# A change to a kernel

A Trainium2 kernel in Tile. Each change is traced through the code before it is run; then its result is given, and at the end why.

## The inputs

From the reference program:

~~~python
D_MODEL = 1024
BATCH = 1
SEQ = 256
DEPTH = 1
N_MIXERS = 4
NORM_EPS = 1e-6
GLA_HEADS = 4
GLA_DK = D_MODEL // 2
GLA_DV = D_MODEL
GLA_RANK = 16
GLA_TAU = 16.0
GLA_CHUNK = 64
GLA_IN = 2 * GLA_DK + 2 * GLA_DV + GLA_RANK
RWKV_HEAD = 64
RWKV_HEADS = D_MODEL // RWKV_HEAD
RWKV_DECAY_RANK = 64
RWKV_A_RANK = 64
RWKV_GATE_RANK = 128
RWKV_GN_EPS = 64e-5
RWKV_SHIFT_MIXES = 6
SB_HEADS = 16
SB_HEAD_DIM = D_MODEL // SB_HEADS
SB_BLOCK = 128
ML_HEADS = 4
ML_DK = D_MODEL // 2
ML_DV = D_MODEL
ML_CHUNK = 64
ML_IN = 2 * ML_DK + 2 * ML_DV + 2 * ML_HEADS
FFN_DIM = 2816
CONV_WIDTH = 3
ATT_HEADS = 8
ATT_HEAD_DIM = 128
KV_LATENT = 256
IDX_HEADS = 8
IDX_DIM = 64
TOPK_MAX = 256
Q_BLOCK = 128
ATT_SCALE = ATT_HEAD_DIM ** -0.5
INDEX_SCALE = (IDX_HEADS ** -0.5) * (IDX_DIM ** -0.5)
DN_HEADS = 8
DN_DK = 128
DN_DV = 128
CONV_WIDTH_2 = 4
CHUNK = 64
N_GROUPS = 4
EXPERTS_PER_GROUP = 8
N_EXPERTS = N_GROUPS * EXPERTS_PER_GROUP
EXPERT_TOPK = 2
EXPERT_FF = 512
MOE_BLOCK = 128
def setup_inputs(seed=0):
    out = dict(first_inputs(seed))
    for name, value in second_inputs(seed + 1).items():
        if name != "x":
            out[name + "_2"] = value
    return out
def setup_inputs(seed=0):
    import zlib
    import numpy as np
    out = dict(_drawn_inputs(seed))
    spreads = {}
    factors = {'l0_gla_out_norm': 2.958,
     'l0_norm2': 2.858,
     'l0_ffn_conv_b': 2.822,
     'b_ada_2': 3.515,
     'kv_norm_g_2': 7.494,
     'dn_norm_g_2': 31.643}
    for name, (base, spread) in spreads.items():
        noise = np.random.default_rng([zlib.crc32(name.encode()), seed]).standard_normal(out[name].shape)
        drawn = base * np.exp(spread * noise) if base else spread * noise
        out[name] = jnp.asarray(drawn.astype(out[name].dtype))
    for name, factor in factors.items():
        out[name] = (out[name] * factor).astype(out[name].dtype)
    return out
~~~

## The kernel

This version passes the check below. Parts that the changes do not touch are left out, as marked.

~~~python
import itertools
from contextlib import ExitStack
import numpy as np
import concourse.bass as bass
import concourse.tile as tile
from concourse import mybir
F32 = mybir.dt.float32
F32R = mybir.dt.float32r
I32 = mybir.dt.int32
AF = mybir.ActivationFunctionType
ALU = mybir.AluOpType
AX = mybir.AxisListType.X
PSUM = bass.MemoryType.PSUM
DRAM = bass.MemoryType.DRAM
T, D = 256, 1024
FF = 2816
NE = 32
CAP = 64
NRAW, NHI, NLO = 6, 4, 4
N_WO, N_UP, DN_ADA = 5, 4, range(18)
BIG = 1e30
ALPHA = float(2.0 ** 0.25)
ATT_SCALE = 128.0 ** -0.5
IDX_SCALE = (8.0 ** -0.5) * (64.0 ** -0.5)
C_COLS = {}
# ... lines 26 to 28 left out
    same = (s // 64) == (t // 64)
# ... lines 30 to 44 left out
    for tb in range(2):
# ... lines 46 to 56 left out
CONST = constants()
N_KEEP = C_COLS["u16"][0]
V_SIZES = [("gcw", 66), ("ucw", 66), ("gcb", 22), ("ucb", 22), ("cvw", 96), ("c", 8), ("bada", 48), ("fn", 8), ("lg", 8),
           ("lb", 8)]
V_COLS = {}
# ... lines 62 to 65 left out
V_N = _o
R_NAMES = ["norm1", "out_norm", "norm2", "ln_g1", "ln_b1"]
R_N = len(R_NAMES) * 1024
S_SIZES = [("kvg", 256), ("dng", 128), ("alog", 8), ("dtb", 8)]
S_COLS = {}
# ... lines 71 to 74 left out
S_N = _o
def build(tc, I, out, dbg=None):
    nc = tc.nc
    with ExitStack() as ctx:
        _build(ctx, tc, nc, I, out, dbg or {})
def _build(ctx, tc, nc, I, out, dbg):
    pe, act, dve, pool = nc.tensor, nc.scalar, nc.vector, nc.gpsimd
    keep = ctx.enter_context(tc.tile_pool(name="keep", bufs=1))
    wp = ctx.enter_context(tc.tile_pool(name="wp", bufs=3))
    resp = ctx.enter_context(tc.tile_pool(name="resp", bufs=2))
    xsp = ctx.enter_context(tc.tile_pool(name="xsp", bufs=1))
    smp = ctx.enter_context(tc.tile_pool(name="smp", bufs=4))
    pm = ctx.enter_context(tc.tile_pool(name="pm", bufs=4, space=PSUM))
    ps = ctx.enter_context(tc.tile_pool(name="ps", bufs=4, space=PSUM))
    dp = ctx.enter_context(tc.tile_pool(name="dp", bufs=1, space=DRAM))
    def tap(name, ap):
        if name in dbg:
            nc.sync.dma_start(out=dbg[name], in_=ap)
    def bank(pool_=None, name="bank"):
        p = ps if pool_ is None else pool_
        return p.tile([128, 512], F32, tag="b", name=name)
    xres = resp.tile([128, 2, 1024], F32, tag="res", name="xres")
    cst = keep.tile([128, N_KEEP], F32, name="cst")
    rstk = ExitStack()
    rp = rstk.enter_context(tc.tile_pool(name="early", bufs=1, side="right", reuse_waits="tile"))
    cst2 = rp.tile([128, CONST.shape[1] - N_KEEP], F32, name="cst2")
    junks = ExitStack()
    junkp = junks.enter_context(tc.tile_pool(name="junkp", bufs=2, side="right", reuse_waits="tile"))
    adas = ExitStack()
    adap = adas.enter_context(tc.tile_pool(name="ada", bufs=1))
    gla = ExitStack()
    gp = gla.enter_context(tc.tile_pool(reuse_waits="tile", name="gla", bufs=1))
    def g4(shape, name):
        return gp.tile([128] + list(shape), F32, tag="g4", name=name, bufs=8)
# ... lines 109 to 113 left out
    mhalf = keep.tile([128, 32], F32, name="mhalf")
    pool.memset(mhalf, -0.5)
    vec = rp.tile([128, V_N], F32, name="vec")
    svec = rp.tile([128, S_N], F32, name="svec")
    def C(n):
        o, s = C_COLS[n]
        return cst[:, o:o + s] if o < N_KEEP else cst2[:, o - N_KEEP:o - N_KEEP + s]
    def V(n):
        o, s = V_COLS[n]
        return vec[:, o:o + s]
    def SV(n):
        o, s = S_COLS[n]
        return svec[:, o:o + s]
    ident = C("ident")
    def row(n, pl, eng=None, **kw):
        r = pl.tile([128, 1024], F32, name="row_" + n, **kw)
        i = R_NAMES.index(n)
        (eng or pool).dma_start(out=r, in_=I["rows"][i * 1024:(i + 1) * 1024].partition_broadcast(128))
        return r
    lo_last, hi_last = [None], [None]
    pins = []
    def wload(src, kn, cn):
        raw = wp.tile([128, kn, cn], F32, tag="raw", name="raw", bufs=NRAW)
        nc.sync.dma_start(out=raw, in_=src)
        lo = wp.tile([128, kn, cn], F32R, tag="lo", name="wlo", bufs=NLO)
        hi = wp.tile([128, kn, cn], F32R, tag="hi", name="whi", bufs=NHI)
        with ExitStack() as st:
            if pins:
                for i in pins.pop(0):
                    st.enter_context(tc.issue_after(i))
            hi_last[0] = act.activation(out=hi, in_=raw, func=AF.Copy).ins
            lo_last[0] = dve.tensor_tensor(out=lo, in0=raw, in1=hi.bitcast(F32), op=ALU.subtract).ins
        return hi, lo
    def kslice(w, k0, kn, c0, cn):
        return w[k0 * 128:(k0 + kn) * 128, c0:c0 + cn].rearrange("(k p) n -> p k n", p=128)
    mm_last = [None]
    def mm3(o, ah, al, bh, bl, start, stop, **kw):
        pe.matmul(o, lhsT=ah, rhs=bh, start=start, stop=False, **kw)
        pe.matmul(o, lhsT=ah, rhs=bl, start=False, stop=False, **kw)
        mm_last[0] = pe.matmul(o, lhsT=al, rhs=bh, start=False, stop=stop, **kw).ins
    def linB_(xs, w, c0, ncols, sink):
        xh, xl = xs
        for ct in range(-(-ncols // 256)):
# ... lines 157 to 167 left out
    def linA_(xs, w, K, c0, sink, head=1, tail=1, fine=1):
        xh, xl = xs
        KT = K // 128
        for ct in range(2):
            p = [bank(pm) for _ in range(2)]
            def part(tb, k0, kn, hi, lo, cs=slice(0, 512)):
                ts = slice(tb * 128, (tb + 1) * 128)
                for k in range(kn):
                    kk = k0 + k
                    mm3(p[tb][:, cs], xh[:, kk, ts], xl[:, kk, ts], hi[:, k, cs], lo[:, k, cs], kk == 0, kk == KT - 1, skip_group_check=fine > 1)
# ... lines 178 to 197 left out
    def turns(*gens):
        gens = list(gens)
        while gens:
            for g in list(gens):
                try:
                    next(g)
                    yield
                except StopIteration:
                    gens.remove(g)
    def run(*gens):
        for _ in turns(*gens):
            pass
    def linA(*a, **k):
        run(linA_(*a, **k))
    def linB(*a, **k):
        run(linB_(*a, **k))
    def xtile(slot, dt=F32, name="xt", shape=(8, 256)):
        return xsp.tile([128] + list(shape), dt, tag=f"x{slot}", name=name)
    def split_pair(h, l):
        return xtile(h, F32R, "xh"), xtile(l, F32R, "xl")
    def tsplit_block(src, tb, xs, scale=1.0):
        xh, xl = xs
        for kq in range(2):
# ... lines 221 to 232 left out
    def rsqrt(ms, eps, n):
        a = smp.tile([128, n], F32, tag="rs_a", name="rs_a")
        r = smp.tile([128, n], F32, tag="rs_r", name="rs_r")
        dve.tensor_scalar(out=a, in0=ms, scalar1=eps, scalar2=None, op0=ALU.add)
        pool.tensor_tensor(out=r, in0=a, in1=mhalf[:, :n], op=ALU.pow)
        return r
    def junk():
        return junkp.tile([128, 516], F32, tag="junk", name="junk")
    def rms_stat(src, n, scale):
        if n <= 512:
            ms = smp.tile([128, 1], F32, tag="ms", name="ms")
            act.activation(out=junk()[:, :n], in_=src, func=AF.Square, scale=scale, accum_out=ms)
            return rsqrt(ms, 1e-6, 1)
        m2 = smp.tile([128, 2], F32, tag="ms2", name="ms2")
        for i in range(2):
            half_stat(m2, i, src[:, i * 512:(i + 1) * 512])
        return half_rms(m2)
    def half_stat(m2, i, src):
        act.activation(out=junk()[:, :512], in_=src, func=AF.Square, scale=1 / 32.0, accum_out=m2[:, i:i + 1])
    def half_rms(m2):
        a = smp.tile([128, 1], F32, tag="rs_a1", name="rs_a1")
        r = smp.tile([128, 1], F32, tag="rs_r1", name="rs_r1")
        dve.scalar_tensor_tensor(out=a, in0=m2[:, 0:1], scalar=1e-6, in1=m2[:, 1:2], op0=ALU.add, op1=ALU.add)
        pow_last[0] = pool.tensor_tensor(out=r, in0=a, in1=mhalf[:, :1], op=ALU.pow).ins
        return r
    xs1 = split_pair(0, 1)
    def norm_split(src, g, tmp, tb, xs, r):
        for c in range(2):
            cs = slice(c * 512, (c + 1) * 512)
            dve.scalar_tensor_tensor(out=tmp[:, cs], in0=src[:, cs], scalar=r, in1=g[c], op0=ALU.mult, op1=ALU.mult)
        return tsplit_block(tmp, tb, xs)
    n1h = n1[:, 0:512], n1[:, 512:1024]
    va = gp.tile([128, 2, 1024], F32, name="va")
    def sink_v(ct, tb, p):
        act.activation(out=va[:, tb, ct * 512:(ct + 1) * 512], in_=p, func=AF.Copy)
    gv = linA_(xs1, I["l0_gla_w_in"], 1024, 1024, sink_v, head=2)
    r1 = rms_stat(xres[:, 0], 1024, 1 / 32.0), rms_stat(xres[:, 1], 1024, 1 / 32.0)
    for tb in range(2):
# ... lines 271 to 278 left out
    condT = adap.tile([128, 8], F32, name="condT")
    ada_acc = {}
    modT = adap.tile([128, 6, 8], F32, name="modT")
    def ada(m, kk):
        raw = wp.tile([128, 1024], F32, tag="raw", name="raw_a", bufs=NRAW)
        nc.sync.dma_start(out=raw, in_=I["w_ada_2"][0][kk * 128:(kk + 1) * 128, m * 1024:(m + 1) * 1024])
        if kk == 0:
            ada_acc[m] = adap.tile([128, 1024], F32, tag="ada", name="ada_acc")
        acc = ada_acc[m]
        with tc.issue_after(lo_last[0]):
# ... lines 289 to 291 left out
            else:
                dve.scalar_tensor_tensor(out=acc, in0=raw, scalar=cs, in1=acc, op0=ALU.mult, op1=ALU.add)
        if kk == 7:
            for jq in range(2):
                p = bank()
                pv = p.rearrange("p (j t) -> p j t", j=4)
                for j in range(4):
                    jj = jq * 4 + j
                    pe.transpose(pv[:, j], acc[:, jj * 128:(jj + 1) * 128], ident)
                jv = junk()[:, :512].rearrange("p (j t) -> p j t", j=4)
                for j in range(4):
# ... lines 303 to 306 left out
    def adas_():
        while ada_todo:
            ada(*ada_todo.pop(0))
            yield
    ada_gen = adas_()
    def ada_with(g):
        for _ in g:
            next(ada_gen, None)
            yield
    rowscr = dp.tile([9, 1024], F32, name="rowscr")
    ro = adap.tile([128, 9, 8], F32, name="ro")
    gbt = keep.tile([128, 2, 8], F32, name="gbt")
    sh1_, sc1_, gt1_, sh2_, sc2_, gt2_ = (modT[:, m] for m in range(6))
    def rows_out(n0, n):
        p = bank()
        pe.transpose(p[0:n * 8, 0:128], ro[:, n0:n0 + n].rearrange("p n j -> p (n j)"), ident)
        oT = adap.tile([n * 8, 128], F32, name=f"oT{n0}")
        dve.tensor_copy(out=oT, in_=p[0:n * 8, 0:128])
        pool.dma_start(out=rowscr[n0:n0 + n].rearrange("n (j c) -> (n j) c", j=8), in_=oT)
    def rows_a():
        dve.scalar_tensor_tensor(out=ro[:, 0], in0=sc1_, scalar=1.0, in1=V("fn"), op0=ALU.add, op1=ALU.mult)
        dve.tensor_scalar(out=ro[:, 1], in0=V("fn"), scalar1=ALPHA, scalar2=None, op0=ALU.mult)
        dve.tensor_copy(out=ro[:, 2], in_=sh1_)
        rows_out(0, 3)
    def rows_b():
        dve.tensor_scalar(out=ro[:, 3], in0=gt1_, scalar1=1.0, scalar2=None, op0=ALU.add)
        dve.tensor_scalar(out=ro[:, 4], in0=gt2_, scalar1=1.0, scalar2=None, op0=ALU.add)
        dve.scalar_tensor_tensor(out=ro[:, 5], in0=sc2_, scalar=1.0, in1=V("lg"), op0=ALU.add, op1=ALU.mult)
        dve.scalar_tensor_tensor(out=ro[:, 6], in0=sc2_, scalar=1.0, in1=V("lb"), op0=ALU.add, op1=ALU.mult)
        dve.tensor_tensor(out=ro[:, 6], in0=ro[:, 6], in1=sh2_, op=ALU.add)
        dve.tensor_scalar(out=ro[:, 7], in0=V("lg"), scalar1=ALPHA, scalar2=None, op0=ALU.mult)
        dve.tensor_scalar(out=ro[:, 8], in0=V("lb"), scalar1=ALPHA, scalar2=None, op0=ALU.mult)
        dve.tensor_copy(out=gbt, in_=ro[:, 5:7])
        rows_out(3, 6)
    def spread(src, n, ct):
        p = bank()
        for j in range(4):
            r = n * 8 + ct * 4 + j
            pe.matmul(p[:, j * 128:(j + 1) * 128], lhsT=ident[0:src.shape[0], r:r + 1].to_broadcast([src.shape[0], 128]), rhs=src, start=True, stop=True)
        return p
    def spread_to(out, src, n):
        for ct in range(2):
            act.activation(out=out[:, ct * 512:(ct + 1) * 512], in_=spread(src, n, ct), func=AF.Copy)
        return out
    def scrow(src, name, pl, **kw):
        r = pl.tile([128, 1024], F32, name=name, **kw)
        pool.dma_start(out=r, in_=src.partition_broadcast(128))
        return r
    with gla:
        w = I["l0_gla_w_in"]
        wup = gp.tile([17, 512], F32, name="wup")
        with tc.issue_after(pow_last[0]):
            pool.dma_start(out=wup, in_=I["wup"])
            onorm = row("out_norm", gp)
        al = gp.tile([32, 256], F32, name="al")
# ... lines 362 to 364 left out
        def sink_q(ct, p):
            act.activation(out=qT[:, ct * 2:ct * 2 + 2], in_=p, func=AF.Copy, scale=128.0 ** -0.5)
        def sink_k(ct, p):
            act.activation(out=kT[:, ct * 2:ct * 2 + 2], in_=p, func=AF.Copy)
        def sink_r(ct, tb, p):
            s = slice(ct * 512, (ct + 1) * 512)
            g = gp.tile([128, 512], F32, tag="gr", name="gr", bufs=2)
            act.activation(out=g, in_=p, func=AF.Silu)
            dve.tensor_tensor(out=og[tb][:, s], in0=og[tb][:, s], in1=g, op=ALU.mult)
        run(gv)
        with tc.issue_after(hi_last[0]):
            act.activation(out=condT, in_=V("c"), func=AF.Silu)
        linB(xs1, I["wal"], 0, 128, lambda ct, p: dve.tensor_copy(out=al[0:16], in_=p[0:16, 0]))
        la = g4([2, 512], "la")
        a = g4([2, 512], "la_a")
        pl = [bank() for _ in range(2)]
        for tb in range(2):
# ... lines 382 to 385 left out
        for tb in range(2):
# ... lines 387 to 415 left out
        for tb in range(2):
# ... lines 417 to 427 left out
        S = [None] * 4
        msq = [smp.tile([128, 4], F32, tag="gms", name="gms", bufs=2) for _ in range(2)]
        og = []
        for tb in range(2):
            og.append(g4([1024], "og"))
            for h in range(4):
# ... lines 434 to 437 left out
                for half in range(2):
# ... lines 439 to 443 left out
                    if n < 3:
                        sp = bank()[:, 0:256]
                        pe.matmul(sp, lhsT=ket[rs, tb, h], rhs=va[rs, tb, vs], start=True, stop=True)
                        sn = gp.tile([128, 256], F32, tag=f"S{h}", name=f"S{h}", bufs=2)
# ... lines 448 to 457 left out
        for tb in range(2):
            tsplit_block(og[tb], tb, xs2)
    x1 = resp.tile([128, 2, 1024], F32, tag="res", name="x1")
    def sink_res(xin, xout, m2, more=None):
        def f(ct, tb, p):
            s = slice(ct * 512, (ct + 1) * 512)
            dve.tensor_tensor(out=xout[:, tb, s], in0=p, in1=xin[:, tb, s], op=ALU.add)
            half_stat(m2[tb], ct, xout[:, tb, s])
            if more:
                more(tb, s)
        return f
    def ms2s():
        return [smp.tile([128, 2], F32, tag="ms2", name="ms2") for _ in range(2)]
# ... lines 471 to 475 left out
    scr = [[dp.tile([8 * 16512], F32, name=f"scr{i}{hg}") for hg in range(2)] for i in range(2)]
    xs3 = split_pair(0, 1)
    hst = ExitStack()
    hp_ = hst.enter_context(tc.tile_pool(reuse_waits="tile", name="hrow", bufs=1))
    with tc.tile_pool(reuse_waits="tile", name="ffn", bufs=2) as fp:
# ... lines 481 to 483 left out
        for tb in range(2):
            ia, iv = norm_split(x1[:, tb], n2h, fp.tile([128, 1024], F32, tag="xn", name="xn2"), tb, xs3, r2[tb])
# ... lines 486 to 492 left out
        hh = fp.tile([128, 22, 256], F32R, name="hh", bufs=1)
        hl = fp.tile([128, 22, 256], F32R, name="hl", bufs=1)
# ... lines 495 to 500 left out
        def conv(p, c, ch, cw, cb, o):
            wv = V(cw).rearrange("p (j c) -> p j c", j=3)
            act.activation(out=o, in_=p[:, c], func=AF.Identity, scale=wv[:, 2, ch:ch + 1], bias=V(cb)[:, ch:ch + 1])
            dve.scalar_tensor_tensor(out=o[:, 1:], in0=p[:, c, :255], scalar=wv[:, 1, ch:ch + 1], in1=o[:, 1:],
                                     op0=ALU.mult, op1=ALU.add)
            dve.scalar_tensor_tensor(out=o[:, 2:], in0=p[:, c, :254], scalar=wv[:, 0, ch:ch + 1], in1=o[:, 2:],
                                     op0=ALU.mult, op1=ALU.add)
        for i in range(11):
            gu = {}
            def sink(nm, cw, cb):
                def f(ct, p):
                    o = fp.tile([128, 2, 256], F32, tag=nm, name=nm)
                    for c in range(2):
                        conv(p, c, i * 2 + c, cw, cb, o[:, c])
                    gu[nm] = o
                return f
# ... lines 517 to 525 left out
        xp = resp.tile([128, 2, 1024], F32, tag="res", name="xp")
        h1 = [fp.tile([128, 1024], F32, tag="xn", name=f"h1{i}") for i in range(2)]
        m2xp = ms2s()
        def scaled(tb, s):
            dve.tensor_tensor(out=h1[tb][:, s], in0=xp[:, tb, s], in1=sc1[:, s], op=ALU.mult)
# ... lines 531 to 544 left out
        for tb in range(2):
# ... lines 546 to 553 left out
    def sink_z(ct, tb, p):
        zv = ytok[tb].rearrange("p (h t) -> p h t", h=8)[:, ct * 4:ct * 4 + 4]
        act.activation(out=zv, in_=h4(p), func=AF.Silu)
        pool.tensor_tensor(out=zv, in0=zv, in1=SV("dng")[:, None, :].to_broadcast([128, 4, 128]), op=ALU.mult)
# ... lines 558 to 562 left out
        for tb in range(2):
# ... lines 564 to 568 left out
    dst = dstk.enter_context(tc.tile_pool(reuse_waits="tile", name="second", bufs=1))
    dnk = ExitStack()
    dnp = dnk.enter_context(tc.tile_pool(reuse_waits="tile", name="dn", bufs=1))
    sbc = ExitStack()
    sb = sbc.enter_context(tc.tile_pool(reuse_waits="tile", name="idx", bufs=1))
    def q4(shape=(128, 4, 256), name="q4", bufs=1):
        return sb.tile(list(shape), F32, tag=name, name=name, bufs=bufs)
    cqk = [dst.tile([128, 8, 256], F32, tag="cq", name="cqk0")]
    ytok = [dnp.tile([128, 1024], F32, name=f"ytok{i}") for i in range(2)]
    bc4 = lambda ap: ap[:, :, None].to_broadcast([128, 4, 128])
    mg = resp.tile([128, 2, 1024], F32, tag="res", name="mg")
    g1_ = dst.tile([128, 2, 1024], F32, name="g1_")
    def sink_g(t):
        def f(ct, tb, p):
            act.activation(out=t[:, tb, ct * 512:(ct + 1) * 512], in_=p, func=AF.Tanh, scale=0.5)
        return f
    def sink_b(t, fin):
        def f(ct, tb, p):
            g = t[:, tb, ct * 512:(ct + 1) * 512]
            dve.scalar_tensor_tensor(out=g, in0=g, scalar=1.0, in1=p, op0=ALU.add, op1=ALU.mult)
            if fin:
                dve.tensor_tensor(out=g, in0=g, in1=g1_[:, tb, ct * 512:(ct + 1) * 512], op=ALU.add)
        return f
    kidx = sb.tile([128, 256], F32, name="kidx")
    smT = sb.tile([128, 256], F32, name="smT")
    def sink_sm(ct, p):
        act.activation(out=kidx[0:64], in_=p[0:64, 0], func=AF.Copy)
        act.activation(out=smT[64:96], in_=p[64:96, 0], func=AF.Copy)
    linB(xsh, I["wsm"], 0, 128, sink_sm)
    pool.dma_start(out=kidx[64:128], in_=kidx[0:64])
    smt = sb.tile([128, 2, 24], F32, name="smt")
    p = bank()
    for tb in range(2):
# ... lines 602 to 607 left out
        hi, lo = wload(kslice(w, k0, 4, 1024, 256), 4, 256)
        for tb in range(2):
# ... lines 610 to 613 left out
    for tb in range(2):
        r = rms_stat(pv[:, tb], 256, 1 / 16.0)
        dve.scalar_tensor_tensor(out=kv[:, tb], in0=pv[:, tb], scalar=r, in1=SV("kvg"), op0=ALU.mult, op1=ALU.mult)
    kvh = dst.tile([128, 2, 256], F32R, name="kvh")
    kvl = dst.tile([128, 2, 256], F32R, name="kvl")
# ... lines 619 to 621 left out
        for tb in range(2):
# ... lines 623 to 627 left out
    wi = sb.tile([128, 2, 8], F32, name="wi")
    dve.tensor_scalar(out=wi, in0=smt[:, :, 0:8], scalar1=IDX_SCALE, scalar2=None, op0=ALU.mult)
    mb = []
    for tb in range(2):
        Sk = 128 * (tb + 1)
        acc = sb.tile([128, 256], F32, tag="iacc", name="iacc", bufs=2)
        for h in range(8):
# ... lines 635 to 637 left out
            rl = sb.tile([128, 256], F32, tag="rl", name="rl", bufs=3)
# ... lines 639 to 645 left out
        v0 = sb.tile([128, 256], F32, tag="tkv", name="tkv", bufs=2)
        v1 = sb.tile([128, 256], F32, tag="tkv", name="tkw", bufs=2)
# ... lines 648 to 651 left out
        for it in range(8):
            m8 = sb.tile([128, 8], F32, tag="m8", name="m8", bufs=2)
            dve.max(out=m8, in_=v0[:, :Sk])
            dve.match_replace(out=v0[:, :Sk], in_to_replace=m8, in_values=v0[:, :Sk], imm_value=-3e38)
        m = dst.tile([128, 256], F32, tag="mb", name="mb", bufs=2)
# ... lines 657 to 659 left out
    cqk.append(xtile(0, name="cqk1"))
    cvs = xtile(1, name="cvs")
    def dn_conv(hg, *others):
        cv = {"q": cqk[hg][:, 0:4], "k": cqk[hg][:, 4:8], "v": cvs[:, hg * 4:hg * 4 + 4]}
        ssq = smp.tile([128, 2, 2, 4], F32, tag="ssq", name="ssq", bufs=2)
        convs = []
        for i, (nm, base) in enumerate((("q", 0), ("k", 8), ("v", 16))):
# ... lines 667 to 691 left out
        def allc():
            for g in convs:
                yield from g
        return cv, ssq, turns(allc(), *others)
    def s16(name, n=8):
        return dst.tile([128, 2, n], F32, name=name)
    b8 = lambda ap: ap[:, None, :].to_broadcast([128, 2, 8])
    av, bv = smt[:, :, 8:16], smt[:, :, 16:24]
    za = sb.tile([128, 2, 8], F32, name="za")
    zb = sb.tile([128, 2, 8], F32, name="zb")
# ... lines 702 to 707 left out
    ea = sb.tile([128, 8], F32, name="ea")
# ... lines 709 to 711 left out
    be = s16("be")
# ... lines 713 to 715 left out
    GG = s16("GG", 16)
    p = bank()
    pv = p[:, 0:32].rearrange("p (t c) -> p t c", t=2)
    for tb in range(2):
# ... lines 720 to 722 left out
    G, GL = GG[:, :, 0:8], GG[:, :, 8:16]
# ... lines 724 to 728 left out
    wr = sb.tile([128, 8, 36], F32, name="wr")
    pool.dma_start(out=wr, in_=I["wr"].rearrange("(k p) n -> p k n", p=128))
    wgb = [keep.tile([128, 8, 36], F32, name="wg"), sb.tile([128, 8, 36], F32, name="wb")]
    wgs = sb.tile([128, 2, 36], F32, name="wgs")
    wst = keep.tile([128, 2, 36], F32, name="wst")
# ... lines 734 to 743 left out
    sb = sbc.enter_context(tc.tile_pool(reuse_waits="tile", name="dnb", bufs=1))
    def dtile(shape, name, bufs=1):
        return sb.tile([128] + list(shape), F32, tag=name, name=name, bufs=bufs)
    def turned(src):
        p = bank()
        for h in range(4):
            pe.transpose(h4(p)[:, h], src[:, h:h + 1].to_broadcast([128, 128]), ident)
        return p
    def dn_prep_a(hg, cv, ssq):
# ... lines 753 to 755 left out
        rqk = smp.tile([128, 2, 2, 4], F32, tag="rqk", name="rqk", bufs=2)
# ... lines 757 to 761 left out
        bk = smp.tile([128, 2, 4], F32, tag="bk", name="bk", bufs=2)
        kg = smp.tile([128, 2, 4], F32, tag="kg", name="kg", bufs=2)
        kt_ = smp.tile([128, 2, 4], F32, tag="kt", name="kt", bufs=2)
# ... lines 765 to 767 left out
        AT = dtile((2, 4, 128), "AT")
        qkT = dst.tile([128, 2, 4, 128], F32, tag="qkT", name="qkT", bufs=2)
        gl = smp.tile([128, 2, 4, 2], F32, tag="gl", name="gl", bufs=2)
        for tb in range(2):
# ... lines 772 to 801 left out
        W = dtile((512,), "am", 2)[0:64, 0:256].rearrange("p (a b) -> p a b", a=16)
# ... lines 803 to 811 left out
    def dn_prep_b(hg, d, others, n):
# ... lines 813 to 815 left out
        TT = dtile((2, 4, 128), "TT")
# ... lines 817 to 819 left out
        for tb in range(2):
# ... lines 821 to 833 left out
        for tb in range(2):
# ... lines 835 to 839 left out
        for l in (4, 5):
# ... lines 841 to 844 left out
            for tb in range(2):
                am = dtile((4, 128), "am", 2)
                pool.tensor_tensor(out=am, in0=AT[:, tb], in1=C(f"m{l}")[:, None, :].to_broadcast([128, 4, 128]), op=ALU.mult)
                X = dtile((4, 128), "X", 2)
# ... lines 849 to 862 left out
        for tb in range(2):
# ... lines 864 to 868 left out
    def dn_chunks(hg, d):
# ... lines 870 to 872 left out
        for n in range(4):
# ... lines 874 to 894 left out
            def inter(start):
                for h in range(4):
                    pe.matmul(pov[rs, h], lhsT=qd[:, h, n * 64:(n + 1) * 64], rhs=St[:, h], start=start and h == 0, stop=False, skip_group_check=True)
# ... lines 898 to 906 left out
            if half == 1:
# ... lines 908 to 911 left out
                ms = smp.tile([128, 4], F32, tag="ms4", name="ms4", bufs=2)
                dve.tensor_reduce(out=ms, in_=jv, op=ALU.add, axis=AX)
                dve.tensor_scalar(out=ms, in0=ms, scalar1=1 / 128.0, scalar2=1e-6, op0=ALU.mult, op1=ALU.add)
                rr = smp.tile([128, 4], F32, tag="rr4", name="rr4", bufs=2)
# ... lines 916 to 925 left out
    qa = dst.tile([128, 8, 256], F32, tag="cq", name="qa")
    def sink_qa(ct, p):
        act.activation(out=qa[:, ct * 2:ct * 2 + 2], in_=p, func=AF.Copy)
    kth, vat = [], []
    def kv_():
        wuk, wuv = (I[n][0].rearrange("h (k p) d -> p (h k) d", p=128) for n in ("w_uk_2", "w_uv_2"))
        for hp in range(4):
            if hp % 2 == 0:
                hi, lo = wload(wuk[:, hp * 4:hp * 4 + 8], 8, 128)
                kth.append(dst.tile([128, 4, 256], F32, tag="qkT", name="kth", bufs=2))
            p = bank(pm)
            pv = p.rearrange("p (c t) -> p c t", c=2)
            for c in range(2):
                hd = hp * 2 + c
                for k in range(2):
                    j = hd % 4 * 2 + k
                    mm3(pv[:, c], hi[:, j], lo[:, j], kvh[:, k], kvl[:, k], k == 0, k == 1)
            act.activation(out=kth[hp // 2][:, (hp % 2) * 2:(hp % 2) * 2 + 2], in_=pv, func=AF.Copy)
            yield
        vt = xtile(2, name="vat", shape=(2, 1024))
        vat.extend([vt[:, 0], vt[:, 1]])
        for ct in range(2):
            hi, lo = wload(wuv[:, ct * 8:ct * 8 + 8], 8, 128)
            hv = hi.rearrange("p (h k) d -> p k h d", k=2)
            lv = lo.rearrange("p (h k) d -> p k h d", k=2)
            for tb in range(2):
                p = bank(pm)
# ... lines 953 to 957 left out
                yield
    def more():
        yield from linA_(xsh, w, 1024, 7000, sink_g(g1_))
        yield from linB_(xsh, w, 0, 1024, sink_qa)
        yield from kv_()
    g1 = more()
    dn_prep_b(1, d1, g1, NB1)
    dn_chunks(1, d1)
    run(g1)
    ydn = split_pair(3, 0)
    for tb in range(2):
        tsplit_block(ytok[tb], tb, ydn)
        tap(f"ytok{tb}", ytok[tb])
    sbc.close()
    dnk.close()
    junks.close()
    rstk.close()
    pre = ctx.enter_context(tc.tile_pool(reuse_waits="tile", name="pre", bufs=1, side="right"))
    rowsT = pre.tile([48, 128], F32, name="rowsT")
    pool.dma_start(out=rowsT, in_=rowscr[3:9].rearrange("n (j c) -> (n j) c", j=8))
    sbc = ExitStack()
    sb = sbc.enter_context(tc.tile_pool(reuse_waits="tile", name="att", bufs=1))
    plist = []
    ahead = []
    for pr in range(NE // 2):
        for nm in ("w_gate_2", "w_up_2"):
            for kk in range(4):
                plist.append((pr, nm, kk, I[nm][0, 2 * pr:2 * pr + 2, kk * 256:(kk + 1) * 256, :].rearrange("e (p k) n -> p e (k n)", k=2)))
        for q in ([pr - 1] if pr and pr != MID + 1 else []) + ([pr] if pr in (MID, NE // 2 - 1) else []):
            for kk in range(4):
                plist.append((q, "w_down_2", kk, I["w_down_2"][0].rearrange("e r n -> (e r) n")[2 * q * 512:(2 * q + 2) * 512, kk * 256:(kk + 1) * 256].rearrange("(q p) n -> p q n", p=128)))
        ahead.append(len(plist))
    ring = [("raw", NRAW), ("lo", NLO), ("hi", NHI)]
    ring = [(wp, t, n) for i in range(max(NRAW, NHI, NLO)) for t, n in ring if i < n] + [("pf", "half", 1)]
    pf, pe_, res_ = ("pf", "pf", NPF), (pre, "pe", NPE), (resp, "res", 2)
    x_ = [(xsp, f"x{i}", 1) for i in range(4)]
    big = [(k - 100, t) for k, t in enumerate([pe_] * NPE + [x_[3], x_[0]] + [pf] * (NPF - 1))] + [(k - 50, t) for k, t in enumerate([x_[1], x_[2], pf])] + [(JOIN, res_)]
    half = [(k - 80, t) for k, t in enumerate(ring)]
    cyc = []
    for i in range(len(plist)):
        big.sort(key=lambda t: t[0])
        if big[0][0] <= half[1][0]:
            cyc.append(big.pop(0)[1])
            big.append((i, cyc[-1]))
        else:
            cyc.append((half.pop(0)[1], half.pop(0)[1]))
            half += [(i, t) for t in cyc[-1]]
    wt = {}
    cnt = [0]
    def wpiece(n=1):
        for _ in range(n):
            if cnt[0] == len(plist):
                return
            pr, nm, kk, src = plist[cnt[0]]
            slot = cyc[cnt[0]]
            cnt[0] += 1
            fm = "p (q n) -> p q n"
            if len(slot) == 2:
                for e, (pl, tg, bf) in enumerate(slot):
                    pl = mp if pl == "pf" else pl
                    t = pl.tile([128, 1024], F32, tag=tg, name="wmoe", bufs=bf)
                    d, s = (t, src[:, e]) if nm != "w_down_2" else (t.rearrange(fm, q=4), src[:, e * 4:e * 4 + 4])
                    nc.sync.dma_start(out=d, in_=s)
                    wt[pr, nm, kk, e] = t
            else:
                pl, tg, bf = slot
                pl = mp if pl == "pf" else pl
                t = pl.tile([128, 2, 1024], F32, tag=tg, name="wmoe", bufs=bf)
                nc.sync.dma_start(out=t if nm != "w_down_2" else t.rearrange("p e (q n) -> p (e q) n", q=4), in_=src)
                for e in range(2):
                    wt[pr, nm, kk, e] = t[:, e]
    yatt = xtile(1, F32R, "yatth"), sb.tile([128, 8, 256], F32R, name="yattl")
    for tb in range(2):
        Sk = 128 * (tb + 1)
        ts = slice(tb * 128, (tb + 1) * 128)
        for hp in range(4):
# ... lines 1034 to 1036 left out
            for c in range(2):
                hd = hp * 2 + c
                pe.matmul(pv[:, c], lhsT=qa[:, hd, ts], rhs=kth[hd // 4][:, hd % 4, :Sk], start=True, stop=True)
            dve.scalar_tensor_tensor(out=s, in0=pv, scalar=ATT_SCALE, in1=mb[tb][:, None, :Sk].to_broadcast([128, 2, Sk]),
                                     op0=ALU.mult, op1=ALU.add)
            mx = smp.tile([128, 2], F32, tag="mx", name="mx")
            dve.tensor_reduce(out=mx, in_=s, op=ALU.max, axis=AX)
            dve.tensor_scalar(out=mx, in0=mx, scalar1=-1.0, scalar2=None, op0=ALU.mult)
            sums = smp.tile([128, 2], F32, tag="sums", name="sums")
# ... lines 1046 to 1052 left out
            for kc in range(tb + 1):
                for h in range(2):
                    pe.transpose(pv[:, kc, h], s[:, h, kc * 128:(kc + 1) * 128], ident)
            pT = q4((128, 2, 2, 128), name="pT", bufs=2)
            act.activation(out=pT[:, :tb + 1], in_=pv, func=AF.Copy)
# ... lines 1058 to 1065 left out
            dve.tensor_tensor(out=ol, in0=pv, in1=oh.bitcast(F32), op=ALU.subtract)
    tap("yatt_h", yatt[0].bitcast(F32))
    tap("yatt_l", yatt[1].bitcast(F32))
    for _ in linA_(ydn, I["w_br_dn_2"][0], 1024, 0, sink_b(g1_, False)):
        if cnt[0] < NPE:
            wpiece()
    wpiece(2)
# ... lines 1073 to 1076 left out
    mp = ctx2.enter_context(tc.tile_pool(reuse_waits="tile", name="moe", bufs=2))
    xsm = split_pair(1, 2)
    for tb in range(2):
        tsplit_block(mg[:, tb], tb, xsm, scale=0.5)
    gt1 = spread_to(mp.tile([128, 1024], F32, name="gt1", tag="xg", bufs=1), rowsT, 0)
    gbi = mp.tile([128, 2, 4, 2], F32, name="gbi", bufs=1)
    for n in range(2):
        pool.dma_start(out=gbi[:, n], in_=rowscr[5 + n].rearrange("(q p k) -> p q k", q=4, k=2))
    def mt(shape, name):
        return mp.tile([128] + list(shape), F32, name=name, bufs=1)
    lst = [smp.tile([128, 4, 6], F32, tag="bnst", name="bnst") for _ in range(2)]
    v3 = resp.tile([128, 2, 1024], F32, tag="res", name="v3")
    v3T = mp.tile([128, 8, 256], F32, tag="pf", name="v3T", bufs=NPF)
    plg = [bank() for _ in range(2)]
    late = []
    def sink_o(c, tb, p):
# ... lines 1093 to 1101 left out
        for q in range(c, c + n, 256):
            dve.bn_stats(out=lst[tb][:, q // 256], in_=v3[:, tb, q:q + 256])
        def more():
            p = bank()
            pv = p.rearrange("p (k t) -> p k t", k=4)
            for i, k in enumerate(ks):
                pe.transpose(pv[:, i], v3[:, tb, k * 128:(k + 1) * 128], ident)
            act.activation(out=v3T[:, ks[0]:ks[-1] + 1, tb * 128:(tb + 1) * 128], in_=pv[:, 0:len(ks)], func=AF.Copy)
            yield 1
            for k in ks:
                pe.matmul(plg[tb][:, 0:36], lhsT=v3T[:, k, tb * 128:(tb + 1) * 128], rhs=wgb[0][:, k], start=k == 0, stop=k == 7)
# ... lines 1113 to 1118 left out
    def lstat(st):
        mvv = smp.tile([128, 2], F32, tag="bnmv", name="bnmv")
        dve.bn_aggr(out=mvv, in_=st)
        return mvv[:, 0:1], rsqrt(mvv[:, 1:2], 1e-5, 1)
    halves = [slice(0, 512), slice(512, 1024)]
    lg = mt([2, 36], "lg")
    mrs = []
    n3 = v3
# ... lines 1127 to 1131 left out
    def route(tb):
        m, r = lstat(lst[tb])
        nm = smp.tile([128, 1], F32, tag="nm", name="nm")
# ... lines 1135 to 1139 left out
        for cs in halves:
# ... lines 1141 to 1159 left out
    def onehots(pr, tb):
        return dve.tensor_tensor(out=dms[pr][:, tb], in0=pos[:, tb, 2 * pr:2 * pr + 2, None].to_broadcast([128, 2, 64]),
                                 in1=C("io64")[:, None, :].to_broadcast([128, 2, 64]), op=ALU.is_equal).ins
    def pick(p, pr, f4, tb):
        for f in range(4):
            ff = f4 * 4 + f
            pe.matmul(p[:, f * 128:(f + 1) * 128], lhsT=n3[:, tb, (ff // 2) * 256 + ff % 2:(ff // 2) * 256 + 256:2], rhs=dms[pr][:, tb].rearrange("p e c -> p (e c)"),
                      start=tb == 0 and f == 0, stop=tb == 1, skip_group_check=True)
    dms = {0: mp.tile([128, 2, 2, 64], F32, tag="dm", name="dm", bufs=1)}
# ... lines 1169 to 1197 left out
    def gather(pr):
        if pr:
            dms[pr] = mp.tile([128, 2, 2, 64], F32, tag="dm", name="dm", bufs=1)
            for tb in range(2):
                onehots(pr, tb)
        dm = dms[pr]
        xg = mp.tile([128, 8, 128], F32, tag="xg", name="xg", bufs=1)
        for f4 in range(2):
            p = picked[f4] if pr == 0 else bank()
            pv = p.rearrange("p (k t) -> p k t", k=4)
            for tb in range(2 if pr else 0):
                pick(p, pr, f4, tb)
            for f in range(4):
                ff = f4 * 4 + f
                act.activation(out=xg[:, ff], in_=pv[:, f], func=AF.Identity, scale=gbi[:, 0, ff // 2, ff % 2:ff % 2 + 1],
                               bias=gbi[:, 1, ff // 2, ff % 2:ff % 2 + 1])
        if pr == 0:
            with tc.issue_after(idm):
                gates()
        dg = dm
        for tb in range(2):
            dve.tensor_tensor(out=dg[:, tb], in0=dm[:, tb], in1=Gm[:, tb, 2 * pr:2 * pr + 2, None].to_broadcast([128, 2, 64]), op=ALU.mult)
        p = bank()
        pv = p[:, 0:256].rearrange("p (k t) -> p k t", k=2)
        for tb in range(2):
            pe.transpose(pv[:, tb], dg[:, tb].rearrange("p e c -> p (e c)"), ident)
        cT = mp.tile([128, 2, 128], F32, tag="cT", name="cT", bufs=3)
        act.activation(out=cT, in_=pv, func=AF.Copy)
        return xg, cT
    NP = NE // 2
# ... lines 1228 to 1235 left out
    novi = mp.tile([1, 1], I32, name="novi", bufs=1)
    dve.tensor_copy(out=novi, in_=p[0:1, 0:1])
    dve.tensor_tensor(out=gov, in0=gov, in1=Gm, op=ALU.mult)
    normT = mp.tile([16, 128], F32, name="normT", bufs=1)
    pool.dma_start(out=normT, in_=I["rows"][3072:5120].rearrange("(q c) -> q c", q=16))
    def overflow():
        def wdyn(nm, kk, rows, shape, e):
            t = mp.tile([128] + shape, F32, tag="xg", name="wdyn", bufs=1)
            pool.dma_start(out=t, in_=I[nm][0, bass.ds(e, 1), kk * rows:(kk + 1) * rows, :].rearrange("o (k p) n -> p (o k) n", p=128))
            return t
        nover = nc.values_load(novi[0:1, 0:1], min_val=0, max_val=1024)
        with tc.If(nover > 0):
            with tc.For_i(0, NE, 1) as e:
                for tb in range(2):
                    a = mp.tile([128, 512], F32, tag="hs", name="oh", bufs=1)
                    for nm in ("w_gate_2", "w_up_2"):
                        gu = bank()
                        for kk in range(4):
                            t = wdyn(nm, kk, 256, [2, 512], e)
                            for k in range(2):
                                f = kk * 2 + k
                                p = bank()
                                pe.transpose(p[:, 0:128], n3[:, tb, f * 128:(f + 1) * 128], ident)
                                hk = mp.tile([128, 128], F32, tag="ye", name="hk")
                                act.activation(out=hk, in_=p[:, 0:128], func=AF.Identity, scale=gbt[:, 0, f:f + 1], bias=gbt[:, 1, f:f + 1])
                                pe.matmul(gu, lhsT=hk, rhs=t[:, k], start=f == 0, stop=f == 7)
                        if nm == "w_gate_2":
                            act.activation(out=a, in_=gu, func=AF.Silu)
                        else:
                            dve.tensor_tensor(out=a, in0=a, in1=gu, op=ALU.mult)
                    p = bank()
                    pv = p.rearrange("p (k t) -> p k t", k=4)
                    for k in range(4):
                        pe.transpose(pv[:, k], a[:, k * 128:(k + 1) * 128], ident)
                    hT = mp.tile([128, 4, 128], F32, tag="hT", name="ohT", bufs=1)
                    act.activation(out=hT, in_=pv, func=AF.Copy)
                    py = [bank() for _ in range(2)]
                    for kk in range(4):
                        t = wdyn("w_down_2", kk, 128, [1, 1024], e)
                        for ct, cs in enumerate(halves):
                            pe.matmul(py[ct], lhsT=hT[:, kk], rhs=t[:, 0, cs], start=kk == 0, stop=kk == 3)
                    for ct, cs in enumerate(halves):
                        a = mp.tile([128, 512], F32, tag="hs", name="oy", bufs=1)
                        dve.scalar_tensor_tensor(out=a, in0=py[ct], scalar=gov[:, tb, bass.ds(e, 1)], in1=gt2[:, cs], op0=ALU.mult, op1=ALU.mult)
                        pe.matmul(yps[tb][ct], lhsT=ident, rhs=a, start=False, stop=False, skip_group_check=True)
    fst = [smp.tile([128, 4, 6], F32, tag="bnst", name="bnst") for _ in range(2)]
    def gate_up(pr, xg):
        gps = {}
        for nm in ("w_gate_2", "w_up_2"):
            p = bank()
            for k in range(8):
                for e in range(2):
                    es = slice(e * 64, e * 64 + 64)
                    pe.matmul(p[es], lhsT=xg[:, k, es], rhs=wt[pr, nm, k // 2, e][:, (k % 2) * 512:(k % 2) * 512 + 512], start=k == 0, stop=k == 7)
            gps[nm] = p
        hs_ = mp.tile([128, 512], F32, tag="hs", name="hs", bufs=1)
        act.activation(out=hs_, in_=gps["w_gate_2"], func=AF.Silu)
        dve.tensor_tensor(out=hs_, in0=hs_, in1=gps["w_up_2"], op=ALU.mult)
        return hs_
    def turn(hs_):
        p = bank()
        pv = p.rearrange("p (k t) -> p k t", k=4)
        for k in range(4):
            pe.transpose(pv[:, k], hs_[:, k * 128:(k + 1) * 128], ident)
        hT = mp.tile([128, 4, 128], F32, tag="hT", name="hT", bufs=1)
        act.activation(out=hT, in_=pv, func=AF.Copy)
        return hT
    def down(pr, hT, cT):
        last = pr == NP - 1
        def combine(c, ye):
            for tb in range(2):
                yq = yps[tb][c // 2][:, c % 2 * 256:c % 2 * 256 + 256]
                pe.matmul(yq, lhsT=cT[:, tb], rhs=ye, start=False, stop=last, skip_group_check=True)
                if last:
                    dve.bn_stats(out=fst[tb][:, c], in_=yq)
        ye = None
        for c in range(4):
            yp = bank()
            for k in range(4):
                for e in range(2):
                    es = slice(e * 64, e * 64 + 64)
                    i = pe.matmul(yp[es, 0:256], lhsT=hT[:, k, es], rhs=wt[pr, "w_down_2", c, e][:, k * 256:(k + 1) * 256], start=k == 0, stop=k == 3)
            if ye is not None:
                with tc.issue_after(i.ins):
                    combine(c - 1, ye)
            ye = mp.tile([128, 256], F32, tag="ye", name="ye")
            dve.tensor_tensor(out=ye, in0=yp[:, 0:256], in1=gt2[:, c * 256:(c + 1) * 256], op=ALU.mult)
        combine(3, ye)
    todo = None
    for pr in range(NP):
# ... lines 1326 to 1328 left out
        if last:
            lgb = mp.tile([128, 2, 1024], F32, tag="pf", name="lgb", bufs=NPF)
            for n in range(2):
                spread_to(lgb[:, n], normT, n)
        hs_, cT_ = gate_up(pr, xg), cT
        if not last and pr != MID:
            xg, cT = gather(pr + 1)
        if pr == 1:
            ax = resp.tile([128, 2, 1024], F32, tag="res", name="ax")
            yps = [[bank(pm) for _ in range(2)] for _ in range(2)]
            gt2 = spread_to(mt([1024], "gt2"), rowsT, 1)
            for ct, cs in enumerate(halves):
                pa, pb = spread(rowsT, 4, ct), spread(rowsT, 5, ct)
                for tb in range(2):
                    dve.tensor_tensor(out=ax[:, tb, cs], in0=n3[:, tb, cs], in1=pa, op=ALU.mult)
                    dve.tensor_tensor(out=ax[:, tb, cs], in0=ax[:, tb, cs], in1=pb, op=ALU.add)
                    pe.matmul(yps[tb][ct], lhsT=ident, rhs=ax[:, tb, cs], start=True, stop=False, skip_group_check=True)
            tap("x3", ax)
        if todo is not None:
            down(*todo)
        todo = pr, turn(hs_), cT_
        if pr == MID or last:
            down(*todo)
            todo = None
        if pr == MID:
            overflow()
            xg, cT = gather(pr + 1)
    mrs = [lstat(fst[tb]) for tb in range(2)]
    fin = mp.tile([128, 2, 1024], F32, tag="pf", name="fin", bufs=NPF)
    for tb in range(2):
        v = fin[:, tb]
        for ct, cs in enumerate(halves):
            dve.scalar_tensor_tensor(out=v[:, cs], in0=yps[tb][ct], scalar=mrs[tb][0], in1=lgb[:, 0, cs], op0=ALU.subtract, op1=ALU.mult)
            dve.scalar_tensor_tensor(out=v[:, cs], in0=v[:, cs], scalar=mrs[tb][1], in1=lgb[:, 1, cs], op0=ALU.mult, op1=ALU.add)
            nc.sync.dma_start(out=out[0, tb * 128:(tb + 1) * 128, cs], in_=v[:, cs])
NPE, NPF, MID, JOIN, N1 = 6, 3, 7, 20, 18
TAIL, ZH, FP_, ZP_, NB0, NB1, FINE = 2, 2, 3, 3, 10, 15, 2
def pack(inputs):
    g = lambda n: np.asarray(inputs[n])
    def fm(a, n):
        return a.reshape(-1, n, 128).transpose(2, 0, 1).reshape(128, -1)
    cw = g("l0_ffn_conv_w")
    cb = g("l0_ffn_conv_b")[None]
    vec = np.concatenate([fm(cw[:, :FF], 22), fm(cw[:, FF:], 22), fm(cb[:, :FF], 22), fm(cb[:, FF:], 22),
                          fm(g("conv_w_2")[0], 24), fm(g("c_2"), 8), fm(g("b_ada_2"), 48), fm(g("final_norm"), 8),
                          fm(g("ln_g_2")[0, 0], 8), fm(g("ln_b_2")[0, 0], 8)], axis=1)
    rows = np.concatenate([g("l0_norm1"), g("l0_gla_out_norm"), g("l0_norm2"), g("ln_g_2")[0, 1], g("ln_b_2")[0, 1]])
    svec = np.concatenate([g("kv_norm_g_2")[0], g("dn_norm_g_2")[0], g("a_log_2")[0], g("dt_bias_2")[0]])
    wup = np.concatenate([g("l0_gla_w_alpha_up"), g("l0_gla_b_alpha")[None]], axis=0)
    wal = np.zeros((D, 128), np.float32)
    wal[:, :16] = g("l0_gla_w_in")[:, 3072:]
    w2 = g("w_in_2")[0]
    wsm = np.zeros((D, 128), np.float32)
    wsm[:, 0:72] = w2[:, 1792:1864]
    wsm[:, 72:88] = w2[:, 4936:4952]
    wr = np.concatenate([g("w_route_grp_2")[0], g("w_route_exp_2")[0]], axis=1)
    res = {"cst": CONST, "vec": vec, "rows": rows, "svec": svec, "wup": wup, "wal": wal, "wsm": wsm, "wr": wr}
    for n in DIRECT:
        res[n] = g(n)
    return {k: np.ascontiguousarray(v) for k, v in res.items()}
DIRECT = ["x", "l0_gla_w_in", "l0_gla_w_out", "l0_ffn_w_up", "l0_ffn_w_down", "w_ada_2", "w_in_2", "w_uk_2",
          "w_uv_2", "w_br_att_2", "w_br_dn_2", "w_out_2", "w_gate_2", "w_up_2", "w_down_2"]
def kernel(**inputs):
    import concourse.bacc as _bacc
    from concourse.bass_utils import run_bass_kernel_spmd as _run
    nc = _bacc.Bacc("TRN2", target_bir_lowering=False, num_devices=1)
    arrays, I = {}, {}
    for n, a in pack(inputs).items():
        arrays[f"in_{n}_dram"] = a
        I[n] = nc.dram_tensor(f"in_{n}_dram", a.shape, mybir.dt.from_np(a.dtype), kind="ExternalInput").ap()
    out = nc.dram_tensor("out_0_dram", (1, T, D), F32, kind="ExternalOutput").ap()
    with tile.TileContext(nc) as tc:
        build(tc, I, out)
    r = _run(nc, [arrays], core_ids=[0])
    return r.results[0]["out_0_dram"]
~~~

## The check

Each version is built for the chip and then run in the instruction-level simulator with its race detector on. The run must end, and the outputs must be finite and agree with the reference within bounds. A version can fail by a data race, a semaphore race, a deadlock, NaN or inf, wrong values, a read of memory that it has not written, or a refusal by the build. The simulator fills memory that was never written with NaN and refuses most reads of bytes that still belong to an earlier tile. Tile gives a tile its slot at its first write; tiles of one tag take their slots in the order in which the code first writes them, while other ready work may be reordered; a deadlock over slots is found when the kernel is built. The race detector takes semaphore waits and drains, with what follows from them, as order. Queue order serves between TensorE's matmuls and transposes, except in the row-tile case below; on another engine it does not order a compute instruction's write after an earlier compute instruction's read, whatever the distance. It also counts as data races, when nothing orders them, two engines on one PSUM bank and 32-partition quadrant, reads included; two matmuls from different row tiles of one tiling mode into one bank and quadrant; and two Pool instructions in which different Q7 cores both read or both write the same 16 partitions, the cores being counted from each operand's start partition. A wait on an engine's compute instruction covers its earlier compute instructions. Most reads of SBUF or PSUM bytes last written under another tensor's name are refused, padding included.

## Change 1, to the kernel above

~~~diff
--- before.py
+++ after.py
@@ -338,11 +338,12 @@
         dve.tensor_scalar(out=ro[:, 8], in0=V("lb"), scalar1=ALPHA, scalar2=None, op0=ALU.mult)
         dve.tensor_copy(out=gbt, in_=ro[:, 5:7])
         rows_out(3, 6)
-    def spread(src, n, ct):
-        p = bank()
+    def spread(src, n, ct, p=None):
+        more, p = p is not None, bank() if p is None else p
         for j in range(4):
             r = n * 8 + ct * 4 + j
-            pe.matmul(p[:, j * 128:(j + 1) * 128], lhsT=ident[0:src.shape[0], r:r + 1].to_broadcast([src.shape[0], 128]), rhs=src, start=True, stop=True)
+            pe.matmul(p[:, j * 128:(j + 1) * 128], lhsT=ident[0:src.shape[0], r:r + 1].to_broadcast([src.shape[0], 128]), rhs=src,
+                      start=not more or j == 0, stop=not more, skip_group_check=more)
         return p
     def spread_to(out, src, n):
         for ct in range(2):
@@ -987,11 +988,10 @@
             for kk in range(4):
                 plist.append((q, "w_down_2", kk, I["w_down_2"][0].rearrange("e r n -> (e r) n")[2 * q * 512:(2 * q + 2) * 512, kk * 256:(kk + 1) * 256].rearrange("(q p) n -> p q n", p=128)))
         ahead.append(len(plist))
-    ring = [("raw", NRAW), ("lo", NLO), ("hi", NHI)]
-    ring = [(wp, t, n) for i in range(max(NRAW, NHI, NLO)) for t, n in ring if i < n] + [("pf", "half", 1)]
+    ring = [("pf", "half", 1)] + [(wp, "raw", NRAW)] * NRAW + [(wp, t, NLO) for i in range(NLO) for t in ("lo", "hi")]
     pf, pe_, res_ = ("pf", "pf", NPF), (pre, "pe", NPE), (resp, "res", 2)
     x_ = [(xsp, f"x{i}", 1) for i in range(4)]
-    big = [(k - 100, t) for k, t in enumerate([pe_] * NPE + [x_[3], x_[0]] + [pf] * (NPF - 1))] + [(k - 50, t) for k, t in enumerate([x_[1], x_[2], pf])] + [(JOIN, res_)]
+    big = [(k - 100, t) for k, t in enumerate([pe_] * NPE + [x_[3], x_[0]] + [pf] * (NPF - 1))] + [(k - 50, t) for k, t in enumerate([x_[1], x_[2], pf, res_])]
     half = [(k - 80, t) for k, t in enumerate(ring)]
     cyc = []
     for i in range(len(plist)):
@@ -1004,6 +1004,10 @@
             half += [(i, t) for t in cyc[-1]]
     wt = {}
     cnt = [0]
+    piece_last = [None]
+    def load(d, s):
+        with tc.issue_after(piece_last[0]) if piece_last[0] else ExitStack():
+            piece_last[0] = nc.sync.dma_start(out=d, in_=s).ins
     def wpiece(n=1):
         for _ in range(n):
             if cnt[0] == len(plist):
@@ -1017,13 +1021,13 @@
                     pl = mp if pl == "pf" else pl
                     t = pl.tile([128, 1024], F32, tag=tg, name="wmoe", bufs=bf)
                     d, s = (t, src[:, e]) if nm != "w_down_2" else (t.rearrange(fm, q=4), src[:, e * 4:e * 4 + 4])
-                    nc.sync.dma_start(out=d, in_=s)
+                    load(d, s)
                     wt[pr, nm, kk, e] = t
             else:
                 pl, tg, bf = slot
                 pl = mp if pl == "pf" else pl
                 t = pl.tile([128, 2, 1024], F32, tag=tg, name="wmoe", bufs=bf)
-                nc.sync.dma_start(out=t if nm != "w_down_2" else t.rearrange("p e (q n) -> p (e q) n", q=4), in_=src)
+                load(t if nm != "w_down_2" else t.rearrange("p e (q n) -> p (e q) n", q=4), src)
                 for e in range(2):
                     wt[pr, nm, kk, e] = t[:, e]
     yatt = xtile(1, F32R, "yatth"), sb.tile([128, 8, 256], F32R, name="yattl")
@@ -1334,16 +1338,16 @@
         if not last and pr != MID:
             xg, cT = gather(pr + 1)
         if pr == 1:
-            ax = resp.tile([128, 2, 1024], F32, tag="res", name="ax")
             yps = [[bank(pm) for _ in range(2)] for _ in range(2)]
             gt2 = spread_to(mt([1024], "gt2"), rowsT, 1)
-            for ct, cs in enumerate(halves):
-                pa, pb = spread(rowsT, 4, ct), spread(rowsT, 5, ct)
+            for ct in range(2):
+                pa = spread(rowsT, 4, ct)
                 for tb in range(2):
-                    dve.tensor_tensor(out=ax[:, tb, cs], in0=n3[:, tb, cs], in1=pa, op=ALU.mult)
-                    dve.tensor_tensor(out=ax[:, tb, cs], in0=ax[:, tb, cs], in1=pb, op=ALU.add)
-                    pe.matmul(yps[tb][ct], lhsT=ident, rhs=ax[:, tb, cs], start=True, stop=False, skip_group_check=True)
-            tap("x3", ax)
+                    spread(rowsT, 5, ct, yps[tb][ct])
+                    for q in range(0, 512, 256):
+                        ax = mp.tile([128, 256], F32, tag="ye", name="ax")
+                        dve.tensor_tensor(out=ax, in0=n3[:, tb, ct * 512 + q:ct * 512 + q + 256], in1=pa[:, q:q + 256], op=ALU.mult)
+                        pe.matmul(yps[tb][ct][:, q:q + 256], lhsT=ident, rhs=ax, start=False, stop=False, skip_group_check=True)
         if todo is not None:
             down(*todo)
         todo = pr, turn(hs_), cT_
@@ -1361,7 +1365,7 @@
             dve.scalar_tensor_tensor(out=v[:, cs], in0=yps[tb][ct], scalar=mrs[tb][0], in1=lgb[:, 0, cs], op0=ALU.subtract, op1=ALU.mult)
             dve.scalar_tensor_tensor(out=v[:, cs], in0=v[:, cs], scalar=mrs[tb][1], in1=lgb[:, 1, cs], op0=ALU.mult, op1=ALU.add)
             nc.sync.dma_start(out=out[0, tb * 128:(tb + 1) * 128, cs], in_=v[:, cs])
-NPE, NPF, MID, JOIN, N1 = 6, 3, 7, 20, 18
+NPE, NPF, MID, N1 = 6, 3, 7, 18
 TAIL, ZH, FP_, ZP_, NB0, NB1, FINE = 2, 2, 3, 3, 10, 15, 2
 def pack(inputs):
     g = lambda n: np.asarray(inputs[n])
~~~

### Trace

1. The hunks in order.
- `spread` takes an optional bank `p`. With one, `start` is set only at j == 0, `stop` is off and the group check is skipped.
- `ring` is reordered: the "half" slot first, then six raw, then lo/hi four times. `big` takes `res_` as its fourth late entry, not at key JOIN.
- `piece_last` and `load` chain the piece DMAs with `tc.issue_after`.
- Both DMA calls in `wpiece` become `load`.
- At pr == 1, `ax` moves from tag "res" to eight [128, 256] tiles of tag "ye". The row-5 broadcast goes straight into `yps`, and `tap("x3", ax)` goes.
- JOIN is dropped from the constants.

2. `spread` with a bank. M is 128, so j = 0 with `start=True` clears the written-bits of all four quadrants of that bank, and j = 1..3 without start find clear bits and overwrite. This is the Trainium skill's PSUM rule: without first_mm, add where the bit is set, overwrite where clear. The following `start=False` matmuls of `ax` on columns q..q+255 find bits set and add. The bank holds row 5 plus n3 times row 4, as before. With `p=None`, start and stop are both True, as before. Closed.

3. Do the K = 48 broadcast and the K = 128 identity matmul into one bank come from different row tiles? `rowsT` starts at partition 0 and so does `ident`; both begin at row 0. The collision named by the check needs different row tiles of one tiling mode, which two operands at row 0 do not form. No fault is found here.

4. `ax` in "ye". Shape [128, 256] equals the `ye` tile, with two slots. DVE writes it from `n3` (SBUF) and `pa` (one PSUM input), PE reads it, and it is then released. `pa` is one ps bank, live over four DVE reads; no other ps bank is asked for meanwhile, since `yps` is in pm. The next "ye" writes come in `down(*todo)`, after these. Closed by the order of the lines.

5. `load`. The first call has no predecessor and uses an empty ExitStack. Later calls add an edge on the sync queue to an earlier-traced DMA. A chain alone makes a cycle only if an early piece's slot waits for a later piece. That needs the slot sequence, run next.

6. Slot sequence, new version. `big` holds keys -100..-91: pe six times, x3, x0, pf, pf. Then -50 x1, -49 x2, -48 pf, -47 res. `half` has 1 + 6 + 8 = 15 entries, keys -80..-66.
- i = 0..9: the ten early bigs, with pf at 8 and 9.
- i = 10: big[0] is -50 and half[1] is -79, so a pair (half, raw). Pairs run to i = 16, leaving the single key -66.
- i = 17: half[1] is now 10, so x1; 18 x2, 19 pf, 20 res.
- i = 21..30: keys 0..9 are not above 10, so pe at 21..26, x3, x0, pf at 29 and 30.
- i = 31: big[0] is 17, half[1] is 10: pairs at 31..37.
- i = 38 x1, 39 x2, 40 pf, 41 res, then 42..51 the ten, with pf at 50 and 51.
The period is 21. The pf pieces are 8, 9, 19; 29, 30, 40; 50, 51, 61; 71, 72, 82; 92, 93, 103; 113, 114, 124; 134, 135, 145; 155, 156, 166; 176, 177, 187.

7. What the pieces are. pr 0 has 0..7; pr 1..6 have 12 each, to 79. pr 7 (MID) has 16, to 95. pr 8 has 8, to 103. pr 9..14 have 12 each, to 175, so 164..171 are gate/up of pr 14 and 172..175 are down of 13. pr 15 has gate/up 176..183, down of 14 at 184..187, down of 15 at 188..191. So 176 and 177 are `w_gate_2` of pr 15, and 187 is the last `w_down_2` piece of pr 14.

8. Chain against slots: piece 21 takes piece 0's slot, freed by `gate_up(0)`, which needs 0..7. Piece 187 takes 166's slot (pr 14 gate/up), freed by `gate_up(14)`. A reuse distance of ten to 21 pieces keeps the needed pieces earlier than the waiting ones. The chain itself gives no cycle here.

9. "res": bufs 2. `v3` keeps one slot to the end; the other goes from piece 20 to 41 to 62. Where the calls of `wpiece` fall relative to `v3`'s first write is left out. No fault is shown.

10. Other tenants of "pf". `NPF` is 3, and besides pieces the tag has `v3T`, `lgb` and `fin`. The code at the last pr is `lgb = mp.tile([128, 2, 1024], F32, tag="pf", name="lgb", bufs=NPF)` followed by `spread_to(lgb[:, n], normT, n)`, all before `hs_, cT_ = gate_up(pr, xg), cT`. Which slot does `lgb` get? Lines 1326-1328 are left out, but the rest of the loop body, with `gate_up`, `gather`, `turn` and `down`, contains no `wpiece`. `wt[15, ...]` must be filled before `gate_up(15)` and `down` read it. So the calls for all 192 pieces precede `lgb` in the code.

11. The three tiles before `lgb` in the tag are therefore pieces 176, 177 and 187. 176 and 177 are freed only when the gate matmuls of `gate_up(15)` have run. 187 is freed by `down(14)`, coded after `gate_up(15)`. No pf slot is free until some matmul of iteration 15 after `lgb` has run.

12. Can those matmuls run first? `spread_to` calls `spread` per ct, each taking `p = bank()` in ps; two n and two ct make four banks, and ps has `bufs=4`. Each is released by the ACT copy into `lgb`, and that copy needs `lgb`'s slot at its first write. `gate_up(15)` asks for `p = bank()` next, a fifth ps tile of tag "b". First writes of one tag follow code order, so its gate bank must wait for a spread bank. The ring closes: gate matmul, spread bank, ACT copy into `lgb`, pf slot, gate matmul. The yp banks of `down(14)` lie in the same tag, later still, so 187 is no way out.

13. Check against the passing version. There, res at key 20 joins after pf 19, so i = 20..29 are the ten, with pf at 28 and 29; pairs at 30..36; x1, x2, pf at 37..39; res at 40; again period 21. The last pf pieces are 175, 176, 186. Piece 175 is down of 13, used in `down(13)` during iteration 14, so `lgb` gets its slot before `gate_up(15)`. The move of `res_` shifts every later index by one and takes that slot away.

14. The `ring` reorder does not cause this: it has 15 entries in both versions. JOIN's only printed use was in `big`, now gone.

15. Weighing: the PSUM accumulation, the "ye" tiles and the DMA chain hold. The cycle between `lgb`'s pf slot and the four ps banks follows from printed lines on every schedule, and a deadlock over slots is found at the build. The forecast is a deadlock at the last expert pair.

Verdict before the run: it deadlocks (chance of passing: 4 in 100).

### Result

The version deadlocked.

~~~text
DeadlockException: Deadlock detected!
Tile bank_10267 (needed by I-10268, InstMatmult from kernel.py::1293) is waiting for a slot of tag 'b' of pool 'ps' (bufs=4); all of that tag's slots are held by bank_10243, bank_10249, bank_10255, bank_10261.
Tile lgb_10242 (needed by I-10248, InstActivation from kernel.py::350) is waiting for a slot of tag 'pf' of pool 'moe' (bufs=3); all of that tag's slots are held by wmoe_10196, wmoe_10198, wmoe_10232.
If the tiles on a line above must be live at the same time, raise bufs= for their tag or give some of them another tag.
  line 1404, in kernel: with tile.TileContext(nc) as tc:
~~~

## Trying a fix

Steps 10 to 12 found this ring: `wmoe_10196`, `wmoe_10198`, `wmoe_10232` are pieces 176, 177, 187; `bank_10267` is the gate bank, and the four `ps` holders are the spread banks. `lgb` must follow `gate_up`, whose gate matmuls free 176 and 177; the new slot sequence can then stay.

~~~diff
--- before.py
+++ after.py
@@ -1331,9 +1331,9 @@
         while cnt[0] < ahead[pr]:
             wpiece()
+        hs_, cT_ = gate_up(pr, xg), cT
         if last:
             lgb = mp.tile([128, 2, 1024], F32, tag="pf", name="lgb", bufs=NPF)
             for n in range(2):
                 spread_to(lgb[:, n], normT, n)
-        hs_, cT_ = gate_up(pr, xg), cT
         if not last and pr != MID:
             xg, cT = gather(pr + 1)
~~~

The gate and up banks now come before the four spread banks, and the gate matmuls wait for nothing of `lgb`. They free the slots of pieces 176 and 177; `lgb` takes one, its copies free the banks, and `down(14)` follows. `fin` finds another slot. No space is added. The remaining risk is a fault that the build stop hid, such as a race around `yps`, the `ye` tiles or the chained loads; nothing printed shows one. Chance of passing: 85 in 100.

The patched version passed the check.

The run confirms that `lgb` finds a slot once `gate_up` of the last pair is written first, and that no second fault shows; the patched version was not run on a chip. The patch cures the fault and gives up only starting `lgb`'s broadcasts before that pair's gate matmuls. The try's "`lgb` must follow `gate_up`" is too strong: another tag with a free slot, or a slot sequence ending as before, would also break the ring.

## Why change 1 failed

The rule is the one stated in the check: tiles of one tag take their slots at first write, in code order. Where every slot of the tag waits for readers coded after a new tile, at least one slot must therefore come free without anything that the new tile's own producers hold.

Before the change, key JOIN = 20 let "res" join behind the ten early keys. One of the last three "pf" holders, piece 175, was then released in trip 14, by `down(13)`, and that protected the early place of `lgb`.

On a chip. The build stops while the instructions are being ordered, so no program exists and nothing reaches a chip.

The trace in hindsight. Steps 11 and 12 decided it, resting on the piece counts of steps 6 and 7, which recount correctly.

Step 8 is false in "A reuse distance of ten to 21 pieces": in `cyc` the same full-size entry returns after 21 pieces, and a half entry after 21, 22 or 36 (10 to 31, 10 to 32, 16 to 52). Its conclusion about the chain stands.

Step 10 inferred the place of the left-out piece calls; the message bears it out, since the three pieces hold their slots while `lgb` waits. Step 9's "`v3` keeps one slot to the end" is too long a life: the last printed read of `v3`, under the name `n3`, is in `gather(15)`, in trip 14. Step 9 left the order of `v3` open because of left-out lines; the reported cycle does not involve "res", and the patched version passes with the new place of "res". It also passes with the PSUM accumulation, the "ye" tiles and the DMA chain unchanged.

To carry over. When a change reorders which slots prefetched pieces take, recount which pieces last hold each tag, and check that any other tile of that tag can get a slot before the instructions that release those pieces need a resource held by that tile's own producers, here the four `ps` banks.
